# A change to a kernel

A Trainium2 kernel in Tile for eight cores. Each change is traced through the code before it is run; then its result is given, and at the end why.

## The inputs

From the reference program:

~~~python
D_MODEL = 1024
BATCH = 1
SEQ = 256
DEPTH = 2
GRID_W = 64
CTX_LEN = 256
EPS = 1e-6
N_HEADS = 8
Q_LORA = 384
KV_LORA = 256
QK_NOPE = 64
QK_ROPE = 32
V_HEAD = 64
ROPE_BASE = 10000.0
Q_BLOCK = 128
ATTN_SCALE = (QK_NOPE + QK_ROPE) ** -0.5
HY_WIDTH = 512
HY_EMB = 17
HY_FILTER_HIDDEN = 64
HY_DECAY_MIN = -math.log(1e-2) / 1.5
HY_DECAY_MAX = -math.log(1e-2) / 0.3
D_FF = 2816
N_EXPERTS = 8
TOP_K = 2
N_DENSE = (DEPTH + 1) // 2
N_MOE = DEPTH // 2
KV_START = Q_LORA
HY_START = KV_START + KV_LORA + QK_ROPE
GATE_START = HY_START + 3 * HY_WIDTH
IN_COLS = GATE_START + 2 * D_MODEL
kernel_name = 'hybrid_mla_hyena_moe_dit_trunk'
~~~

The reference program's inputs, by name, type and shape, before any split over the cores:

~~~text
x: bfloat16 [1, 256, 1024]
c: bfloat16 [1, 1024]
ctx: bfloat16 [1, 256, 1024]
c_ctx: bfloat16 [1024]
w_mod: bfloat16 [2, 1024, 6144]
b_mod: bfloat16 [2, 6144]
norm1_g: bfloat16 [2, 1024]
norm2_g: bfloat16 [2, 1024]
w_in: bfloat16 [2, 1024, 4256]
q_norm_g: bfloat16 [2, 384]
kv_norm_g: bfloat16 [2, 256]
w_uq: bfloat16 [2, 384, 768]
w_uk: bfloat16 [2, 256, 512]
w_uv: bfloat16 [2, 256, 512]
hy_short_w: bfloat16 [2, 3, 1536]
hy_short_b: bfloat16 [2, 1536]
hy_w1: bfloat16 [2, 17, 64]
hy_b1: bfloat16 [2, 64]
hy_w2: bfloat16 [2, 64, 64]
hy_b2: bfloat16 [2, 64]
hy_w3: bfloat16 [2, 64, 1024]
hy_freq: bfloat16 [2, 64]
hy_decay: bfloat16 [2, 2, 512]
hy_bias: bfloat16 [2, 512]
w_br_attn: bfloat16 [2, 512, 1024]
w_br_hy: bfloat16 [2, 512, 1024]
w_out: bfloat16 [2, 1024, 1024]
ffn_w_gate: bfloat16 [1, 1024, 2816]
ffn_w_up: bfloat16 [1, 1024, 2816]
ffn_w_down: bfloat16 [1, 2816, 1024]
moe_router: bfloat16 [1, 1024, 8]
moe_w_gate: bfloat16 [1, 8, 1024, 2816]
moe_w_up: bfloat16 [1, 8, 1024, 2816]
moe_w_down: bfloat16 [1, 8, 2816, 1024]
final_g: bfloat16 [1024]
~~~

## The kernel

This version passes the check below. Parts that the changes do not touch are left out, as marked.

~~~python
import math
import numpy as np
import concourse.bass as bass
from concourse import mybir
BF = mybir.dt.bfloat16
F16 = mybir.dt.float16
F32 = mybir.dt.float32
U32 = mybir.dt.uint32
ACT = mybir.ActivationFunctionType
ALU = mybir.AluOpType
AX = mybir.AxisListType
CORES = ("core_a", "core_b", "hbm")
GROUPS = [list(range(8))]
EPS = 1e-6
D = 1024
def input_shard_spec():
    return {
        "x": (None, CORES, None),
        "ctx": (None, CORES, None),
        "w_mod": (None, None, CORES),
        "b_mod": (None, CORES),
        "w_uq": (None, None, CORES),
# ... lines 23 to 33 left out
def _tables():
# ... lines 35 to 58 left out
    col = np.tile(np.arange(64, dtype=f32), 4)
# ... lines 60 to 98 left out
    h[0, 768:800] = 1
    t["pk16"] = np.ascontiguousarray(h[:, 128:576])
    t["ident"] = np.eye(128, dtype=np.float16)
    t["iota"] = np.tile(np.arange(256, dtype=f32)[None, :], (128, 1))
    t["eye8"] = np.eye(8, dtype=f32)
    return t
def kernel(tc, ins, outs):
    nc = tc.nc
    T = {k: nc.inline_tensor(v, name="tab_" + k) for k, v in _tables().items()}
    spid = nc.sync.partition_id()
    V, S, G, PE = nc.vector, nc.scalar, nc.gpsimd, nc.tensor
# ... lines 110 to 112 left out
    with stack:
        P = stack.enter_context(tc.sbuf_pool(name="p1", bufs=1))
        P2 = stack.enter_context(tc.sbuf_pool(name="p2", bufs=2))
        PS = stack.enter_context(tc.psum_pool(name="psmm", bufs=6))
        PT = stack.enter_context(tc.psum_pool(name="pstr", bufs=2))
        def sb(name, shape, dt=F32, tag=None, pool=P):
            return pool.tile(shape, dt, name=name, tag=tag or name)
        def mm_ps(name, shape=(128, 512)):
            return PS.tile(list(shape), F32, name=name, tag="mm")
        def tr_ps(name, shape, dt=F16):
            return PT.tile(list(shape), dt, name=name, tag="tr")
        adma = nc.scalar.dma_start
        hold = [None]
        def after(ins):
            hold[0] = ins.ins
        flight = []
        def dma(out, in_, slow=1, room=2.5):
            d = nc.sync.dma_start(out=out, in_=in_)
            sync = mybir.DependencyInfo(mybir.DependencyClass.Sync, mybir.DependencyReason.DATA)
            if hold[0] is not None:
                tc.add_manual_dep(d.ins, hold[0].name, sync, reason="bulk load behind the exchange")
            t = 0.0
            for i_, c_ in reversed(flight):
                if t >= room:
                    tc.add_manual_dep(d.ins, i_.name, sync, reason="few loads in flight")
                    break
                t += c_
            size = math.prod(out.shape) * (4 if out.dtype == F32 else 2)
            flight.append((d.ins, size * slow / 330e3))
            return d
        warm = sb("warm", [1, 8], F32)
        V.memset(warm[:], 0.0)
        S.activation(warm[:, 0:1], warm[:, 1:2], ACT.Silu)
        def table(func, ins):
            with tc.issue_after(ins.ins):
                S.activation(warm[:, 2:3], warm[:, 1:2], func)
        gdma = nc.gpsimd.dma_start
        rows = sb("rows", [64, 128], BF)
        rowb = sb("rowb", [32, 128], BF)
        cc_in = sb("cc_in", [128, 2, 8], BF)
        adma(out=cc_in[:, 0, :], in_=ins["c"].rearrange("o (p k) -> p (o k)", k=8))
        adma(out=cc_in[:, 1, :], in_=ins["c_ctx"].rearrange("(p k) -> p k", k=8))
        wmods, wlats, whgs, wuqs, wuks, wuvs, wbrs, wouts = {}, {}, {}, {}, {}, {}, {}, {}
        def load_wmod(l):
            wmods[l] = sb("wmod%d" % l, [128, 8, 768], BF, tag="wmod")
            wv = ins["w_mod"][l].rearrange("(p k) n -> p k n", k=8)
            return [lambda kk=kk: dma(out=wmods[l][:, kk:kk + 2, :], in_=wv[:, kk:kk + 2, :]) for kk in range(0, 8, 2)]
        for f in load_wmod(0):
            f()
        id16 = sb("id16", [128, 128], F16)
        adma(out=id16[:], in_=T["ident"][:, :])
        adma(out=rows[0:12, :], in_=ins["b_mod"].rearrange("l (i n) -> (l i) n", n=128))
        adma(out=rows[12:28, :], in_=ins["norm1_g"].rearrange("l (k p) -> (l k) p", p=128))
        for i, nm in enumerate(("hy_b1", "hy_b2", "hy_freq")):
            gdma(out=rows[28 + i:29 + i, :], in_=ins[nm].rearrange("(o l) k -> o (l k)", o=1))
        hw1 = sb("hw1", [17, 2, 64], BF)
        adma(out=hw1[:], in_=ins["hy_w1"].rearrange("l k n -> k l n"))
        zf = sb("zf", [17, 256], F32)
        adma(out=zf[:], in_=T["zfeat"][:, :])
        hw2 = sb("hw2", [128, 64], BF)
        adma(out=hw2[:], in_=ins["hy_w2"].rearrange("l k n -> (l k) n"))
        x2 = sb("x2", [128, 512])
        x2b = sb("x2b", [128, 512], BF, tag="tB")
        for s, nm in ((0, "x"), (1, "ctx")):
            for h in range(2):
                gdma(out=x2b[h * 64 + s * 32:h * 64 + s * 32 + 32, :],
                     in_=ins[nm][0][:, h * 512:(h + 1) * 512])
        gdma(out=rowb[0:16, :], in_=ins["norm2_g"].rearrange("l (k p) -> (l k) p", p=128))
        gdma(out=rowb[16:22, :], in_=ins["q_norm_g"].rearrange("l (k p) -> (l k) p", p=128))
        gdma(out=rowb[22:26, :], in_=ins["kv_norm_g"].rearrange("l (k p) -> (l k) p", p=128))
        ident = id16[:]
        k32 = sb("k32", [128, 264], F32)
        def load_win(l):
            wv = ins["w_in"][l].rearrange("(k p) n -> p k n", p=128)
            wl = sb("wlat%d" % l, [128, 8, 672], BF, tag="wlat")
            wlats[l] = wl
            return [lambda kk=kk: dma(out=wl[:, kk:kk + 2, :], in_=wv[:, kk:kk + 2, 0:672]) for kk in range(0, 8, 2)]
        def load_whg(l):
            wv = ins["w_in"][l].rearrange("(k p) n -> p k n", p=128)
            wh = sb("whg%d" % l, [128, 8, 448], BF, tag="whg")
            whgs[l] = wh
            return ([lambda g=g: dma(out=wh[:, :, g * 64:(g + 1) * 64],
                                     in_=wv[:, :, ds(spid * 64 + 672 + g * 512, 64)], slow=2) for g in range(3)]
                    + [lambda g=g: dma(out=wh[:, :, 192 + g * 128:192 + (g + 1) * 128],
                                       in_=wv[:, :, ds(spid * 128 + 2208 + g * 1024, 128)], slow=2) for g in (1, 0)])
        def load_attn(l):
            a = sb("wuqr%d" % l, [128, 3, 96], BF, tag="wuqr")
            dma(out=a[:], in_=ins["w_uq"][l].rearrange("(k p) n -> p k n", p=128))
            b = sb("wukvr%d" % l, [128, 2, 2, 64], BF, tag="wukvr")
            dma(out=b[:, 0], in_=ins["w_uk"][l].rearrange("(k p) n -> p k n", p=128))
            dma(out=b[:, 1], in_=ins["w_uv"][l].rearrange("(k p) n -> p k n", p=128))
            wuqs[l], wuks[l] = a, b
        def load_out(l):
            wb = sb("wbr%d" % l, [128, 8, 128], BF, tag="wbr")
            dma(out=wb[0:64], in_=ins["w_br_attn"][l].rearrange("(r p) n -> p r n", p=64), slow=2)
            dma(out=wb[64:128], in_=ins["w_br_hy"][l].rearrange("(r p) n -> p r n", p=64), slow=2)
            wbrs[l] = wb
            wo = sb("wout%d" % l, [128, 8, 1024], BF, tag="wout")
            wv = ins["w_out"][l].rearrange("(k p) n -> p k n", p=128)
            wouts[l] = wo
            return [lambda kk=kk: dma(out=wo[:, kk:kk + 1, :], in_=wv[:, kk:kk + 1, :]) for kk in range(8)]
        dma(out=k32[:], in_=T["pk32"][:, :])
        hw3 = sb("hw3", [128, 2, 64], BF)
# ... lines 216 to 218 left out
        for l in range(2):
            dma(out=hw3[l * 64:(l + 1) * 64], in_=ins["hy_w3"][l].rearrange("k (f c) -> k f c", f=2)[:, :, ds(spid * 64, 64)])
            dma(out=hdec[:, l], in_=ins["hy_decay"][l][:, ds(spid * 64, 64)].partition_broadcast(128))
        dftm = sb("dftm", [128, 2, 512], F16)
        wl0 = load_win(0)
        wl0[0]()
        wl0[1]()
        krow = sb("krow", [128, 64], F32)
        def load_mixer_small():
            dma(out=krow[64:128, :], in_=T["krow"][:, :, :].rearrange("c a b -> (c a) b")[ds(spid * 64, 64), :])
            for l in range(2):
                dma(out=hbias[:, l], in_=ins["hy_bias"][l][ds(spid * 64, 64)].partition_broadcast(128))
            dma(out=hsw[0:6], in_=ins["hy_short_w"].rearrange("l j (g c) -> (l j) g c", g=3)[:, :, ds(spid * 64, 64)])
            dma(out=hsw[6:8], in_=ins["hy_short_b"].rearrange("l (g c) -> l g c", g=3)[:, :, ds(spid * 64, 64)])
            dma(out=dftm[:], in_=T["dft"][:, :, :])
        k16 = sb("k16", [128, 448], F16)
        idftm = sb("idftm", [128, 4, 256], F16)
        ropeq = sb("ropeq", [128, 256], F32)
        fg = sb("fg", [128, 8, 704], BF, tag="ffnw")
        fgv = ins["ffn_w_gate"][0].rearrange("(k p) n -> p k n", p=128)
        fuv = ins["ffn_w_up"][0].rearrange("(k p) n -> p k n", p=128)
        fd = sb("fd", [128, 3, 1024], BF, tag="ffnd")
        iota = sb("iota", [128, 256], F32)
        selc = sb("selc", [128, 8], F32)
        rtr = sb("rtr", [128, 8, 8], BF)
        fing = sb("fing", [128, 256], BF)
        def load_hyena_consts():
            dma(out=idftm[:], in_=T["idft"][:, :, :])
        def load_ffn():
            for kk in range(0, 8, 4):
                dma(out=fg[:, kk:kk + 4, 0:352], in_=fgv[:, kk:kk + 4, :])
                dma(out=fg[:, kk:kk + 4, 352:704], in_=fuv[:, kk:kk + 4, :])
        def load_ffn_down():
            for i in range(2):
                dma(out=fd[:, i, :], in_=ins["ffn_w_down"][0][i * 128:(i + 1) * 128, :])
            dma(out=fd[0:96, 2, :], in_=ins["ffn_w_down"][0][256:352, :])
        def load_moe_small():
            dma(out=iota[:], in_=T["iota"][:, :])
            dma(out=selc[:], in_=T["eye8"][:, :].rearrange("a b -> (a b)")[ds(spid * 8, 8)].partition_broadcast(128))
            dma(out=rtr[:], in_=ins["moe_router"][0].rearrange("(k p) e -> p k e", p=128))
            for q in range(4):
                dma(out=fing[q * 32:(q + 1) * 32, :], in_=ins["final_g"][q * 256:(q + 1) * 256].partition_broadcast(32))
        moe_q = []
        def moe_load(n):
            for _ in range(n):
                if moe_q:
                    moe_q.pop(0)()
        prm = sb("prm", [128, 31], F32)
        prb = sb("prb", [128, 26], F32)
        pst = tr_ps("prm_ps", [128, 72], BF)
        ident_b = sb("ident_b", [128, 128], BF)
        V.tensor_copy(ident_b[:], ident)
        PE.transpose(pst[:, 0:31], rows[0:31, :], ident_b[0:31, 0:31])
        V.tensor_copy(prm[:], pst[:, 0:31])
        silc = sb("silc", [128, 8, 2], F16)
        S.activation(silc[:].rearrange("p k s -> p s k"), cc_in[:], ACT.Silu)
        def late_params():
            psb = tr_ps("prb_ps", [128, 72], BF)
            PE.transpose(psb[:, 0:26], rowb[0:26, :], ident_b[0:26, 0:26])
            V.tensor_copy(prb[:], psb[:, 0:26])
        def n1g(l):
            return prm[:, 12 + l * 8:20 + l * 8]
        def n2g(l):
            return prb[:, l * 8:(l + 1) * 8]
        cw_vx = sb("cw_vx", [128, 8], F32)
        cw_x0 = sb("cw_x0", [64, 8], F32)
        def conv_params():
            pst = tr_ps("cw_ps", [128, 16], BF)
            PE.transpose(pst[:, 0:8], hsw[:].rearrange("a g c -> a (g c)")[:, 0:128], ident_b[0:8, 0:8])
            PE.transpose(pst[0:64, 8:16], hsw[:].rearrange("a g c -> a (g c)")[:, 128:192], ident_b[0:8, 0:8])
            V.tensor_copy(cw_vx[:], pst[:, 0:8])
            V.tensor_copy(cw_x0[:], pst[0:64, 8:16])
        modt, grow = {}, {}
        def send(cc, sem, out, in_, pattern, sizes=None, kind="repeat"):
            return cc.remote_dma_broadcast_einops(out, in_, remote_sem=sem, sizes=sizes, **{kind: pattern})
        def mod_cols(l):
            ps = mm_ps("ad_ps", (128, 6, 2))
            mine = sb("admine%d" % l, [128, 6, 2], F32)
            for i in range(6):
                for k in range(8):
                    PE.matmul(ps[:, i, :], lhsT=wmods[l][:, k, i * 128:(i + 1) * 128], rhs=silc[:, k, :],
                              start=(k == 0), stop=(k == 7))
            last = V.tensor_tensor(mine[:], ps[:], prm[:, l * 6:l * 6 + 6].unsqueeze(2).to_broadcast([128, 6, 2]), ALU.add)
            ev = sb("adall%d" % l, [128, 8, 12], F32)
            return mine[:].rearrange("p a b -> p (a b)"), ev, last
        def mod_use(l, ev):
            evb = ev[:].rearrange("p r (i s) -> p (r i) s", s=2)
            for part in range(2):
                A = sb("moda%d%d" % (l, part), [128, 8, 2], F32)
                g = n1g(l) if part == 0 else n2g(l)
                b0 = part * 24
                V.scalar_tensor_tensor(A[:], evb[:, b0 + 8:b0 + 16, :], 1.0,
                                       g.unsqueeze(2).to_broadcast([128, 8, 2]), ALU.add, ALU.mult)
                modt[l, part] = (A, evb[:, b0:b0 + 8, :].unsqueeze(2))
            return evb
        def mod_gates(l, evb):
            res = []
            n = 2 if l == 0 else 1
            for i in range(2):
                gb = sb("gb", [128, 8, n, 32], F16, tag="gb")
                src = evb[:, 16 + 24 * i:24 + 24 * i, 0:n]
                V.tensor_scalar(gb[:], src.unsqueeze(3).to_broadcast([128, 8, n, 32]), 0.5 if i == 0 else 1.0, None, ALU.mult)
                gp = mm_ps("grow_ps")
                w = 512 if l == 0 else 256
                for k in range(8):
                    q, kk = (k // 4, k % 4) if l == 0 else (k // 2, k % 2)
                    m = n * 32
                    PE.matmul(gp[q * m:(q + 1) * m, kk * 128:(kk + 1) * 128], lhsT=gb[:, k].rearrange("p s t -> p (s t)"),
                              rhs=ident, start=True, stop=True, tile_position=(0, q * m))
                gt = sb("grow%d_%d" % (l, i), [128, w], F16, tag="g%s%d" % ("rs"[l], i))
                S.activation(gt[:], gp[:, 0:w], ACT.Copy)
                res.append(gt)
            grow[l] = res
        def allgather(out, in_, pattern, sizes=None):
            with tc.collective(replica_groups=GROUPS, shared_outs=[out], sems=1) as cc:
                (recv,) = cc.sems
                inc = cc.remote_dma_broadcast_einops(out, in_, remote_sem=recv, repeat=pattern, sizes=sizes)
                cc.wait_inc(recv, inc, acquire=[out])
        def alltoall(out, in_, pattern, sizes=None):
            with tc.collective(replica_groups=GROUPS, shared_outs=[out], sems=1) as cc:
                (recv,) = cc.sems
                inc = cc.remote_dma_broadcast_einops(out, in_, remote_sem=recv, rearrange=pattern, sizes=sizes)
                cc.wait_inc(recv, inc, acquire=[out])
# ... lines 342 to 347 left out
        def sin_of(fb, src_ps, b, fr, nm):
            MAG = 12582912.0
            a = fb[:, 0:256]
            V.tensor_scalar(a, src_ps, b, fr, ALU.add, ALU.mult)
            n_ = fb[:, 256:512]
            V.tensor_scalar(n_, a, 1.0 / (2 * math.pi), MAG, ALU.mult, ALU.add)
            V.tensor_scalar(n_, n_, MAG, 2 * math.pi, ALU.subtract, ALU.mult)
            V.tensor_tensor(a, a, n_, ALU.subtract)
            V.tensor_scalar(a, a, math.pi, -math.pi, ALU.min, ALU.max)
            o = fb[:, 512 + 256 * nm:768 + 256 * nm]
            return o, S.activation(o, a, ACT.Sin)
        def hyena_filters():
            fb = sb("fb", [128, 2048], F32, tag="agB")
            V.tensor_copy(hw1f[:], hw1[:].rearrange("p l n -> p (l n)"))
            for l in range(2):
                V.tensor_copy(hw2f[l * 64:(l + 1) * 64, l * 64:(l + 1) * 64], hw2[l * 64:(l + 1) * 64, :])
            ps = mm_ps("f1", (128, 256))
            PE.matmul(ps[:], lhsT=hw1f[:], rhs=zf[:], start=True, stop=True)
            h1, _ = sin_of(fb, ps[:], prm[:, 28:29], prm[:, 30:31], 0)
            ps = mm_ps("f2", (128, 256))
            PE.matmul(ps[:], lhsT=hw2f[:], rhs=h1, start=True, stop=True)
            h2, sin2 = sin_of(fb, ps[:], prm[:, 29:30], prm[:, 30:31], 1)
            w3 = fb[:, 1024:1152]
            V.tensor_copy(w3, hw3[:].rearrange("p a b -> p (a b)"))
            dabs = fb[:, 512:768].rearrange("p (l n) -> p l n", l=2)
            kf = fb[:, 1152:1664]
            kk = kf.rearrange("p (l i n) -> p l i n", l=2, i=2)
            with tc.issue_after(sin2.ins):
                S.activation(dabs, hdec[:].rearrange("p l a b -> p l (a b)"), ACT.Abs)
                for i in range(2):
                    S.activation(kk[:, :, i, :], dabs, ACT.Exp, scale=k32[:, 259 + i:260 + i])
            return fb, h2, w3, kf, kk
        def hyena_spectra(fb, h2, w3, kf, kk):
            for l in range(2):
                ps = mm_ps("f3", (128, 256))
                for i in range(2):
                    PE.matmul(ps[:, i * 128:(i + 1) * 128], lhsT=h2[l * 64:(l + 1) * 64, i * 128:(i + 1) * 128],
                              rhs=w3[l * 64:(l + 1) * 64, :], start=True, stop=True)
                V.tensor_tensor(kk[:, l], kk[:, l], ps[:].rearrange("p (i n) -> p i n", i=2), ALU.mult)
            V.memset(kk[0:1, :, 0, 64:128], 0.0)
            ka = fb[:, 0:256].bitcast(F16)
            S.activation(ka, kf, ACT.Abs)
            kav = ka.rearrange("p (l i n) -> p l i n", l=2, i=2)
            ps = mm_ps("f4", (128, 2, 128))
            for i in range(2):
                PE.matmul(ps[:], lhsT=ones16[:], rhs=kav[:, :, i, :], start=(i == 0), stop=(i == 1))
            rn1 = fb[:, 1664:1920].rearrange("p (l f c) -> p l f c", l=2, f=2)
            rn = fb[:, 1920:2048].rearrange("p (l c) -> p l c", l=2)
            V.tensor_copy(rn1, ps[:].rearrange("p l (f c) -> p l f c", f=2))
            V.tensor_tensor(rn, rn1[:, :, 0], rn1[:, :, 1], ALU.add)
            V.reciprocal(rn, rn)
            k4 = kf.rearrange("p (l m c) -> p l m c", l=2, m=4)
            V.tensor_tensor(k4, k4, rn.unsqueeze(2).to_broadcast([128, 2, 4, 64]), ALU.mult)
            sd = sb("sd", [128, 2, 2, 2, 64], F16)
            kv = kf.rearrange("p (l i f c) -> p (l i) f c", l=2, i=2, f=2)
            for q, op in enumerate((ALU.add, ALU.subtract)):
                V.tensor_tensor(sd[:, q].rearrange("p l i c -> p (l i) c"), kv[:, :, 0, :], kv[:, :, 1, :], op)
            ps = mm_ps("f5", (128, 4, 2, 64))
            for ft in range(4):
                for i in range(2):
                    PE.matmul(ps[:, ft], lhsT=dftm[:, i, ft * 128:(ft + 1) * 128],
                              rhs=sd[:, 0 if ft < 2 else 1, :, i, :], start=(i == 0), stop=(i == 1))
            pn = mm_ps("f6", (1, 2, 64))
            for i in range(2):
                PE.matmul(pn[:], lhsT=dftm[:, i, 256:257], rhs=sd[:, 0, :, i, :], start=(i == 0), stop=(i == 1))
            p1 = sb("fp1", [128, 2, 2, 64], F32)
            p2 = sb("fp2", [128, 2, 2, 64], F32)
            p4 = sb("fp4", [128, 2, 2, 64], F32)
            V.tensor_tensor(p1[:], ps[:, 0:2], hbias[:].unsqueeze(1).to_broadcast([128, 2, 2, 64]), ALU.add)
            V.tensor_copy(p2[:], ps[:, 2:4])
            V.memset(p2[0:1, 0], 0.0)
            G.tensor_copy(p4[:], p1[:])
            V.tensor_tensor(p4[0:1, 0], pn[:], hbias[0:1], ALU.add)
            for l in range(2):
                filt[l] = (p1[:, :, l, :], p2[:, :, l, :], p4[:, :, l, :])
        I32 = mybir.dt.int32
        def rsqrt4(src, eps, nm):
            w = sb("rq" + nm, [128, 8], F32, tag="rq", pool=P2)
            x, x4, y, t, z, t2, z2 = (w[:, i:i + 1] for i in range(7))
            V.tensor_scalar(x, src, eps, None, ALU.add)
            V.tensor_scalar(x4, src, eps, 0.25, ALU.add, ALU.mult)
            V.tensor_scalar(y.bitcast(I32), x.bitcast(I32), -0.5, float(0x5F3759DF), ALU.mult, ALU.add)
            V.scalar_tensor_tensor(t, y, x, y, ALU.mult, ALU.mult)
            V.scalar_tensor_tensor(z, t, -3.0, y, ALU.add, ALU.mult)
            V.scalar_tensor_tensor(t2, z, x4, z, ALU.mult, ALU.mult)
            V.scalar_tensor_tensor(z2, t2, -3.0, z, ALU.add, ALU.mult)
            return z2
        def row_rstd(xt, width, pair, nm):
            junk = sb("junk", [128, 512], BF, tag="tA")
            ss = sb("ss" + nm, [128, 1], F32)
            S.activation(junk[:, 0:width], xt, ACT.Square, accum_out=ss[:])
            ps = mm_ps("ss_ps", (128, 1))
            PE.matmul(ps[:], lhsT=pair, rhs=ss[:], start=True, stop=True)
            return rsqrt4(ps[:], D * EPS, nm)
        def norm_pre(nm):
            r = row_rstd(x2[:], 512, k32[:, 0:128], nm)
            xn = sb("xn", [128, 512], F16, tag="xn")
            V.tensor_scalar(xn[:], x2[:], r, 8.0, ALU.mult, ALU.mult)
            pt = tr_ps("xnT", [128, 4, 128])
            for j in range(4):
                PE.transpose(pt[:, j, :], xn[:, j * 128:(j + 1) * 128], ident)
            return pt
        def norm_T(l, part, pt):
            A, ev = modt[l, part]
            hl = sb("hl", [128, 8, 64], F16, tag="hl")
            ptv = pt[:].rearrange("c j (h s t) -> c h j s t", h=2, s=2)
            tmp = sb("hltmp", [128, 8, 2, 32], F32, tag="tB")
            fin = []
            for h in range(2):
                hs_ = slice(h * 4, (h + 1) * 4)
                V.tensor_tensor(tmp[:, hs_], ptv[:, h], A[:, hs_].unsqueeze(3).to_broadcast([128, 4, 2, 32]), ALU.mult)
                fin.append(V.tensor_tensor(hl[:, hs_].rearrange("p k (s t) -> p k s t", s=2), tmp[:, hs_],
                                           ev[:, hs_, 0, :].unsqueeze(3).to_broadcast([128, 4, 2, 32]), ALU.add))
            return hl, fin
        attw = {}
        def attn_weights(l):
            wq = sb("wqx%d" % l, [128, 3, 128], F16, tag="wqx")
            for j in range(3):
                g = prb[:, 16 + l * 3 + j:17 + l * 3 + j]
                V.tensor_scalar(wq[:, j, 0:96], wuqs[l][:, j, :], g, None, ALU.mult)
            V.tensor_copy(wq[:, :, 96:112], wq[:, :, 80:96])
            V.tensor_copy(wq[:, :, 112:128], wq[:, :, 64:80])
            wkv = sb("wkv%d" % l, [128, 2, 2, 64], F16, tag="wkv")
            for j in range(2):
                g = prb[:, 22 + l * 2 + j:23 + l * 2 + j]
                V.tensor_scalar(wkv[:, :, j, :], wuks[l][:, :, j, :], g, None, ALU.mult)
            attw[l] = (wq, wkv)
        def mixer(l, w, pt):
            nq = 2 if l == 0 else 1
            TW = 64 if l == 0 else 32
            NT = 8 * TW
            W = nq * 256
            hT = sb("hT%d" % l, [128, 8, 8, TW], F16, tag="agA")
            LT = sb("LT%d" % l, [128, 8, 384], F16, tag="agL")
            hl, fin = norm_T(l, 0, pt)
            src = hl
            if l == 1:
                src = sb("hl1", [128, 8, 32], F16)
                fin[1] = S.activation(src[:], hl[:, :, 0:32], ACT.Copy)
            cc_ = tc.collective(replica_groups=GROUPS, shared_outs=[hT[:], LT[:]], sems=2)
            cc = cc_.__enter__()
            inc = send(cc, cc.sems[0], hT[:].rearrange("p r k t -> p r (k t)"),
                       src[:].rearrange("p k t -> p (k t)"), "R p f -> S p R f")
            w["hT"](fin[1])
            cc.wait_inc(cc.sems[0], inc, acquire=[hT[:]])
            lat = mm_ps("lat", (128, 384))
            for k in range(8):
# ... lines 495 to 503 left out
            t1 = sb("kr1", [128, 32], F32, tag="kr1")
            t2 = sb("kr2", [128, 32], F32, tag="kr2")
            V.tensor_tensor(t1[64:128], lat[64:128, 256:288], krow[64:128, 0:32], ALU.mult)
            V.tensor_tensor(t2[64:128, 0:16], lat[64:128, 272:288], krow[64:128, 32:48], ALU.mult)
            V.tensor_tensor(t2[64:128, 16:32], lat[64:128, 256:272], krow[64:128, 48:64], ALU.mult)
            G.memset(st[64:128, 256:320], 0.0)
            V.tensor_tensor(st[64:128, 320:384].rearrange("p (a b) -> p a b", a=2),
# ... lines 511 to 520 left out
            inc = send(cc, cc.sems[1], LT[:], lt[:], "R p f -> S p R f")
            cc.wait_inc(cc.sems[1], inc, acquire=[LT[:]])
            cc_.__exit__(None, None, None)
            w["LT"](lti)
            wh = whgs[l]
            hTv = hT[:].rearrange("p r k (s t) -> p k s r t", t=32)
            def proj(c0, m):
                ps = mm_ps("proj")
                for k in range(8):
                    PE.matmul(ps[0:m, 0:W], lhsT=wh[:, k, c0:c0 + m], rhs=hTv[:, k],
                              start=(k == 0), stop=(k == 7))
                return ps
# ... lines 533 to 545 left out
            OC = sb("OC%d" % l, [128, 8, W], F16, tag="agB")
# ... lines 547 to 568 left out
            YY = sb("YY", [128, 4, 2, 64], F16, tag="YY")
            ta = sb("ya", [128, 2, 2, 64], F32, tag="ya")
            tb = sb("yb", [128, 2, 2, 64], F32, tag="yb")
            tc_ = sb("yc", [128, 2, 2, 64], F32, tag="tA")
            td = sb("yd", [128, 2, 2, 64], F32, tag="sg")
            def bc(p_):
                return p_.unsqueeze(2).to_broadcast([128, 2, nq, 64])
# ... lines 576 to 615 left out
                dg = sb("dg", [128, 128], F16, tag="dg", pool=P2)
# ... lines 617 to 648 left out
            cc_.__exit__(None, None, None)
            w["att"](oi)
            w["gates"]()
            mT = sb("mT%d" % l, [128, 8, TW], F16, tag="mT")
            m1 = sb("m1", [128, 512], F32, tag="tA")
            m2 = sb("m2", [128, 512], F32, tag="tB")
            mR = sb("mR%d" % l, [128, 8, TW], F16, tag="mR")
            ph = mm_ps("ph")
            pa = mm_ps("pa")
# ... lines 658 to 660 left out
            for s in range(nq):
# ... lines 662 to 665 left out
                mi = V.tensor_tensor(mT[:, :, s * 32:(s + 1) * 32], m1[:, sl].rearrange("p (r t) -> p r t", r=8),
                                     m2[:, sl].rearrange("p (r t) -> p r t", r=8), ALU.add)
            alltoall(mR[:], mT[:], "R p S f -> S p R f")
            w["mR"](mi)
            mix = mm_ps("mix")
            ncol = 512 if l == 0 else 256
            for k in range(8):
                for h in range(1024 // ncol):
                    PE.matmul(mix[h * TW:(h + 1) * TW, 0:ncol], lhsT=mR[:, k, :],
                              rhs=wouts[l][:, k, h * ncol:(h + 1) * ncol], start=(k == 0), stop=(k == 7),
                              tile_position=(0, h * TW))
            xr = x2 if l == 0 else x1
            tmp = sb("rtmp", [128, 512], F32, tag="tA")
            V.tensor_tensor(tmp[:, 0:ncol], mix[:, 0:ncol], grow[l][0][:], ALU.mult)
            V.tensor_tensor(xr[:], xr[:], tmp[:, 0:ncol], ALU.add)
        x1 = sb("x1", [128, 256], F32)
        wgv = ins["moe_w_gate"][0, 0].rearrange("(k p) n -> p k n", p=128)
# ... lines 683 to 687 left out
        def queue_group(t_):
            g = nxt[0]
            nxt[0] += 1
            wgu[g] = t_
            for a, wv in ((0, wgv), (1, wuv_)):
                for kk in (0, 4):
                    moe_q.append(lambda a=a, wv=wv, kk=kk: dma(
                        out=t_[:, a, kk:kk + 4], in_=wv[:, kk:kk + 4, g * 256:(g + 1) * 256]))
        def queue_down(t_, n):
            for i in range(n):
                f = nxt[1]
                if f >= 22:
                    return
                nxt[1] += 1
                wdt[f] = t_[:, i * 1024:(i + 1) * 1024]
                moe_q.append(lambda f=f: dma(out=wdt[f], in_=wdv[:, f, :]))
        def gview(ap):
            return ap.rearrange("p (a k n) -> p a k n", a=2, k=8)
        for g in range(4):
            queue_group(gview(sb("wgu%d" % g, [128, 4096], BF)[:]))
        mine, ev, last = mod_cols(0)
        V.tensor_copy(x2[:], x2b[:])
        pt0 = norm_pre("n10")
        fparts = hyena_filters()
        allgather(ev[:], mine, "R p f -> S p R f")
        late_params()
        evb0 = mod_use(0, ev)
        after(last)
        wl0[2]()
        wl0[3]()
        load_mixer_small()
        wh0 = load_whg(0)
        for f in wh0[0:3]:
            f()
        def l0_hT(i_):
            after(i_)
            for f in wh0[3:5]:
                f()
            load_attn(0)
            load_hyena_consts()
            dma(out=k16[:], in_=T["pk16"][:, :])
            dma(out=ropeq[:], in_=T["ropeq"][:, :])
        def l0_LT(i_):
            after(i_)
            wo0.extend(load_out(0))
            for f in load_win(1):
                f()
            moe_load(4)
            conv_params()
            hyena_spectra(*fparts)
            with tc.issue_after(i_.ins):
                attn_weights(0)
        wo0 = []
        def l0_hy(i_):
            after(i_)
            for f in wo0[0:4]:
                f()
            moe_load(2)
        def l0_att(i_):
            after(i_)
            for f in wo0[4:8]:
                f()
        def l0_mR(i_):
            after(i_)
            load_ffn()
            load_ffn_down()
            for f in load_wmod(1):
                f()
        mixer(0, dict(hT=l0_hT, LT=l0_LT, conv=lambda: None, hy=l0_hy, att=l0_att, mR=l0_mR, gates=lambda: mod_gates(0, evb0)), pt0)
        hl, fin = norm_T(0, 1, norm_pre("n20"))
        h2T = sb("h2T", [128, 8, 8, 64], F16, tag="agA")
        with tc.collective(replica_groups=GROUPS, shared_outs=[h2T[:]], sems=2) as cc:
            for hh in range(2):
                inc = send(cc, cc.sems[hh], h2T[:, :, hh * 4:hh * 4 + 4, :].rearrange("p r k t -> p r (k t)"),
                           hl[:, hh * 4:hh * 4 + 4, :].rearrange("p k t -> p (k t)"), "R p f -> S p R f")
                cc.wait_inc(cc.sems[hh], inc, acquire=[h2T[:, :, hh * 4:hh * 4 + 4, :]])
        after(fin[1])
        for f in load_whg(1):
            f()
        load_attn(1)
        wo1 = load_out(1)
        for f in wo1:
            f()
        load_moe_small()
        moe_load(100)
        act = sb("fact", [128, 3, 4, 8, 16], BF, tag="th")
        for ft in range(3):
            m = 128 if ft < 2 else 96
            pg = mm_ps("pg")
            pu = mm_ps("pu")
            for kh in range(2):
                for o_, ps in ((0, pg), (352, pu)):
                    for k in range(kh * 4, kh * 4 + 4):
                        PE.matmul(ps[0:m], lhsT=fg[:, k, o_ + ft * 128:o_ + ft * 128 + m], rhs=h2T[:, :, k, :],
                                  start=(k == 0), stop=(k == 7))
            sg = sb("sg", [128, 512], F32, tag="sg")
            si = S.activation(sg[0:m], pg[0:m], ACT.Silu)
            acti = V.tensor_tensor(act[0:m, ft].rearrange("p i r t -> p r i t"),
                            sg[0:m].rearrange("p (r i t) -> p r i t", r=8, i=4),
# ... lines 787 to 789 left out
        YR = sb("YR", [128, 4, 2, 512], BF, tag="agC")
# ... lines 791 to 793 left out
        for h in range(2):
            for i in range(4):
                ps = mm_ps("dn")
                for ft in range(3):
                    m = 128 if ft < 2 else 96
                    PE.matmul(ps[:], lhsT=act[0:m, ft, i].rearrange("p r t -> p (r t)"), rhs=fd[0:m, ft, h * 512:(h + 1) * 512],
                              start=(ft == 0), stop=(ft == 2))
                if i % 2 == 0:
                    yi = V.tensor_copy(y0[:, i, h, :], ps[:])
                else:
                    S.activation(y0[:, i, h, :], ps[:], ACT.Copy)
            inc = send(cc, cc.sems[h], YR[:, :, h, :], y0[:, :, h, :], "R (S p) i n -> S (R p) i n", sizes=dict(i=4),
                       kind="rearrange")
            cc.wait_inc(cc.sems[h], inc, acquire=[YR[:, :, h, :]])
        cc_.__exit__(None, None, None)
        after(yi)
        mine, ev1, last = mod_cols(1)
        allgather(ev1[:], mine, "R p f -> S p R f")
        with tc.issue_after(yi.ins):
            attn_weights(1)
        for h in range(2):
            for i in range(4):
                PE.matmul(fo[h * 64:(h + 1) * 64, :], lhsT=k16[:, i * 64:64 + i * 64], rhs=YR[:, i, h, :],
                          start=(i == 0), stop=(i == 3), tile_position=(0, h * 64))
        tmp = sb("rtmp", [128, 512], F32, tag="tA")
        V.tensor_tensor(tmp[:], fo[:], grow[0][1][:], ALU.mult)
        V.tensor_tensor(x2[:], x2[:], tmp[:], ALU.add)
        pt1 = norm_pre("n11")
        evb1 = mod_use(1, ev1)
        tw = sb("wgu4", [128, 6144], BF, tag="wmod")
        queue_group(gview(tw[:, 0:4096]))
# ... lines 825 to 829 left out
        def l1_hT(i_):
            after(i_)
            moe_load(4)
        def l1_LT(i_):
            after(i_)
            t_ = sb("wd_wlat", [128, 5120], BF, tag="wlat")
            queue_group(gview(t_[:, 0:4096]))
            queue_down(t_[:, 4096:5120], 1)
            moe_load(8)
        def l1_hy(i_):
            after(i_)
            moe_load(6)
            for q in range(4):
                h = q // 2
                V.tensor_copy(x1[q * 32:(q + 1) * 32, :], x2[h * 64:h * 64 + 32, (q % 2) * 256:(q % 2 + 1) * 256])
        def l1_att(i_):
            after(i_)
            queue_group(gview(sb("wgu7", [128, 4096], BF, tag="agA")[:]))
            queue_group(gview(sb("wgu9", [128, 4096], BF, tag="y0")[:]))
            queue_down(sb("wd_whg", [128, 3072], BF, tag="whg")[:], 3)
            moe_load(6)
        def l1_mR(i_):
            after(i_)
            moe_load(8)
        mixer(1, dict(hT=l1_hT, LT=l1_LT, conv=lambda: None, hy=l1_hy, att=l1_att, mR=l1_mR, gates=lambda: mod_gates(1, evb1)), pt1)
        queue_group(gview(sb("wgu8", [128, 4096], BF, tag="agC")[:]))
        queue_down(sb("wd_agL", [128, 3072], BF, tag="agL")[:], 3)
        queue_group(gview(sb("wgu10", [128, 4096], BF, tag="agB")[:]))
        queue_down(sb("wd_out", [128, 8192], BF, tag="wout")[:], 8)
        queue_down(sb("wd_th", [128, 2048], BF, tag="th")[:], 2)
        XA = sb("XA", [128, 2, 1024], F16, tag="mr4")
        CM = sb("CM", [128, 2, 8], F32)
        r = row_rstd(x1[:], 256, k32[:, 128:256], "n21")
        xn = sb("xn1", [128, 256], F16)
        xi = V.tensor_scalar(xn[:], x1[:], r, 8.0, ALU.mult, ALU.mult)
        cc_ = tc.collective(replica_groups=GROUPS, shared_outs=[XA[:], CM[:]], sems=2)
        cc = cc_.__enter__()
        inc = 0
        for q in range(4):
            inc += send(cc, cc.sems[0], XA[:, :, q * 256:(q + 1) * 256], xn[q * 32:(q + 1) * 32, :],
                        "R (i p) n -> S (R p) i n", sizes=dict(i=2))
        cc.wait_inc(cc.sems[0], inc, acquire=[XA[:]])
        after(xi)
        moe_load(4)
        A2, ev2 = modt[1, 1]
        pt = tr_ps("xn1T", [128, 2, 128])
        for j in range(2):
            PE.transpose(pt[:, j, :], xn[:, j * 128:(j + 1) * 128], ident)
        hl2 = sb("hl2", [128, 4, 2, 32], F16)
        ta = sb("hl2t", [128, 4, 2, 32], F32, tag="tB")
        ptv = pt[:].rearrange("c j (q t) -> c q j t", q=4)
        av = A2[:, :, 0].rearrange("p (q j) -> p q j", j=2)
        bv = ev2[:, :, 0, 0].rearrange("p (q j) -> p q j", j=2)
        V.tensor_tensor(ta[:], ptv, av.unsqueeze(3).to_broadcast([128, 4, 2, 32]), ALU.mult)
        V.tensor_tensor(hl2[:], ta[:], bv.unsqueeze(3).to_broadcast([128, 4, 2, 32]), ALU.add)
        lg = mm_ps("lg", (32, 8))
# ... lines 886 to 905 left out
        cmi = V.tensor_tensor(cm[:], cmb[:, 0], cmb[:, 1], ALU.add)
        inc = send(cc, cc.sems[1], CM[:], cm[:], "R (i p) e -> S (R p) i e", sizes=dict(i=2))
        cc.wait_inc(cc.sems[1], inc, acquire=[CM[:]])
        cc_.__exit__(None, None, None)
        after(cmi)
        moe_load(100)
        CMs = sb("CMs", [128, 2, 8], F32)
        V.tensor_tensor(CMs[:], CM[:], selc[:].unsqueeze(1).to_broadcast([128, 2, 8]), ALU.mult)
# ... lines 914 to 919 left out
        pos = mm_ps("pos", (128, 2))
        PE.matmul(pos[:, 0:1], lhsT=k16[:, 320:448], rhs=msk[:, 0:1], start=True, stop=True)
        PE.matmul(pos[:, 1:2], lhsT=k16[:, 320:448], rhs=msk[:, 1:2], start=True, stop=False)
        PE.matmul(pos[:, 1:2], lhsT=ones16[:], rhs=msk[:, 0:1], start=False, stop=True)
        poss = sb("poss", [128, 2], F32)
        V.tensor_copy(poss[:], pos[:, 0:2])
        cnt = sb("cnt", [1, 1], mybir.dt.int32)
        yo = [sb("yo0", [128, 2, 512], BF, tag="idftm"), sb("yo1", [128, 2, 512], BF, tag="x2")]
        def moe_hidden(s0, n, nm):
            oh = sb("oh", [128, 2, 96], F16, tag="oh")
            ohw = sb("ohw", [128, 2, 96], F16, tag="ohw")
# ... lines 931 to 974 left out
        def moe_sum(fo, MRh, h):
            for q in (2 * h, 2 * h + 1):
                for i in range(2):
                    PE.matmul(fo[q * 32:(q + 1) * 32, :], lhsT=k16[:, 256 + i * 32:288 + i * 32],
                              rhs=MRh[:, i, (q % 2) * 256:(q % 2 + 1) * 256], start=(i == 0), stop=(i == 1), tile_position=(0, q * 32))
        ohT0, ma0 = moe_hidden(0, 96, "a")
# ... lines 981 to 986 left out
        ET = mybir.EngineType
        cval = nc.values_load(cnt[0:1, 0:1], min_val=0, max_val=256)
        MR = [sb("MR0", [128, 2, 512], BF, tag="tA"), sb("MR1", [128, 2, 512], BF, tag="sg")]
        cc_ = tc.collective(replica_groups=GROUPS, shared_outs=[MR[0][:], MR[1][:]], sems=2)
        cc = cc_.__enter__()
        for h in range(2):
            moe_down(ohT0, ma0, 96, h)
            inc = send(cc, cc.sems[h], MR[h][:], yo[h][:], "R (S p) i n -> S (R p) i n", sizes=dict(i=2), kind="rearrange")
            cc.wait_inc(cc.sems[h], inc, acquire=[MR[h][:]])
        cc_.__exit__(None, None, None)
        with tc.If(cval > 96):
            for s0 in (96, 176):
# ... lines 999 to 1014 left out
                ohT = sb("ohTb", [128, 2, 128], F16, tag="ohTb")
                pt = tr_ps("ohTp2", [128, 2, 128])
                for i in range(2):
                    PE.transpose(pt[0:n, i, :], ohw[:, i, :], ident)
                V.tensor_copy(ohT[0:n], pt[0:n])
                mb = sb("mactb", [128, 22, 80], F16, tag="mactb")
                for g in range(11):
# ... lines 1022 to 1024 left out
                    sg = sb("msg2", [80, 256], F32, tag="msg", pool=P2)
                    S.activation(sg[:], pg[:, 0, :], ACT.Silu)
                    at = sb("mat", [80, 256], F16, tag="mat")
                    V.tensor_tensor(at[:], sg[:], pg[:, 1, :], ALU.mult)
                    pt = tr_ps("matT", [128, 2, 80])
                    for f in range(2):
                        PE.transpose(pt[:, f, :], at[:, f * 128:(f + 1) * 128], ident[0:80, 0:80])
                    V.tensor_copy(mb[:, 2 * g:2 * g + 2, :], pt[:])
                for h in range(2):
                    moe_down(ohT, mb, n, h)
                    MR2 = sb("MR2", [128, 2, 512], BF, tag="tB")
                    alltoall(MR2[:], yo[h][:], "R (S p) i n -> S (R p) i n", sizes=dict(i=2))
                    f2 = mm_ps("fo2", (128, 256))
                    moe_sum(f2, MR2, h)
                    hp_ = slice(h * 64, (h + 1) * 64)
                    t2 = sb("rtmp2", [128, 256], F32, tag="zT2")
                    V.tensor_tensor(t2[hp_], f2[hp_], grow[1][1][hp_], ALU.mult)
                    V.tensor_tensor(x1[hp_], x1[hp_], t2[hp_], ALU.add)
        fo = mm_ps("fo1", (128, 256))
        for h in range(2):
            moe_sum(fo, MR[h], h)
        tmp = sb("rtmpf", [128, 256], F32, tag="rf")
        V.tensor_tensor(tmp[:], fo[:], grow[1][1][:], ALU.mult)
        V.tensor_tensor(x1[:], x1[:], tmp[:], ALU.add)
        r = row_rstd(x1[:], 256, k32[:, 128:256], "nf")
        ob = sb("ob", [128, 256], BF)
        tmp = sb("rtmpo", [128, 512], F32, tag="tA")
        V.tensor_scalar(tmp[:, 0:256], x1[:], r, 8.0, ALU.mult, ALU.mult)
        V.tensor_tensor(ob[:], tmp[:, 0:256], fing[:], ALU.mult)
        OA = sb("OA", [128, 2, 1024], BF, tag="mr4")
        with tc.collective(replica_groups=GROUPS, shared_outs=[OA[:]], sems=1) as cc:
            (recv,) = cc.sems
            inc = 0
            for q in range(4):
                inc += cc.remote_dma_broadcast_einops(OA[:, :, q * 256:(q + 1) * 256], ob[q * 32:(q + 1) * 32, :],
                                                      remote_sem=recv, repeat="R (i p) n -> S (R p) i n", sizes=dict(i=2))
            cc.wait_inc(recv, inc, acquire=[OA[:]])
        ov = outs[0][0].rearrange("(r i p) n -> i r p n", i=2, p=16)
# ... lines 1063 to 1065 left out
~~~

## The check

Each version is built for the chip and then run in the instruction-level simulator with its race detector on. The run must end, and the outputs must be finite and agree with the reference within bounds. A version can fail by a data race, a semaphore race, a deadlock, NaN or inf, wrong values, a read of memory that it has not written, or a refusal by the build. The simulator fills memory that was never written with NaN and refuses most reads of bytes that still belong to an earlier tile. Tile gives a tile its slot at its first write; tiles of one tag take their slots in the order in which the code first writes them, while other ready work may be reordered; a deadlock over slots is found when the kernel is built. The race detector takes semaphore waits and drains, with what follows from them, as order. Queue order serves between TensorE's matmuls and transposes, except in the row-tile case below; on another engine it does not order a compute instruction's write after an earlier compute instruction's read, whatever the distance. It also counts as data races, when nothing orders them, two engines on one PSUM bank and 32-partition quadrant, reads included; two matmuls from different row tiles of one tiling mode into one bank and quadrant; and two Pool instructions in which different Q7 cores both read or both write the same 16 partitions, the cores being counted from each operand's start partition. A wait on an engine's compute instruction covers its earlier compute instructions. Most reads of SBUF or PSUM bytes last written under another tensor's name are refused, padding included.

## Change 1, to the kernel above

~~~diff
--- before.py
+++ after.py
@@ -142,13 +142,16 @@
             return d
         warm = sb("warm", [1, 8], F32)
         V.memset(warm[:], 0.0)
-        S.activation(warm[:, 0:1], warm[:, 1:2], ACT.Silu)
         def table(func, ins):
             with tc.issue_after(ins.ins):
                 S.activation(warm[:, 2:3], warm[:, 1:2], func)
         gdma = nc.gpsimd.dma_start
         rows = sb("rows", [64, 128], BF)
         rowb = sb("rowb", [32, 128], BF)
+        zf = sb("zf", [17, 256], F32)
+        adma(out=zf[:], in_=T["zfeat"][:, :])
+        hw1 = sb("hw1", [17, 2, 64], BF)
+        adma(out=hw1[:], in_=ins["hy_w1"].rearrange("l k n -> k l n"))
         cc_in = sb("cc_in", [128, 2, 8], BF)
         adma(out=cc_in[:, 0, :], in_=ins["c"].rearrange("o (p k) -> p (o k)", k=8))
         adma(out=cc_in[:, 1, :], in_=ins["c_ctx"].rearrange("(p k) -> p k", k=8))
@@ -160,17 +163,15 @@
         for f in load_wmod(0):
             f()
         id16 = sb("id16", [128, 128], F16)
-        adma(out=id16[:], in_=T["ident"][:, :])
+        for i, nm in enumerate(("hy_b1", "hy_b2", "hy_freq")):
+            gdma(out=rows[28 + i:29 + i, :], in_=ins[nm].rearrange("(o l) k -> o (l k)", o=1))
+        gdma(out=id16[:], in_=T["ident"][:, :])
         adma(out=rows[0:12, :], in_=ins["b_mod"].rearrange("l (i n) -> (l i) n", n=128))
         adma(out=rows[12:28, :], in_=ins["norm1_g"].rearrange("l (k p) -> (l k) p", p=128))
-        for i, nm in enumerate(("hy_b1", "hy_b2", "hy_freq")):
-            gdma(out=rows[28 + i:29 + i, :], in_=ins[nm].rearrange("(o l) k -> o (l k)", o=1))
-        hw1 = sb("hw1", [17, 2, 64], BF)
-        adma(out=hw1[:], in_=ins["hy_w1"].rearrange("l k n -> k l n"))
-        zf = sb("zf", [17, 256], F32)
-        adma(out=zf[:], in_=T["zfeat"][:, :])
         hw2 = sb("hw2", [128, 64], BF)
-        adma(out=hw2[:], in_=ins["hy_w2"].rearrange("l k n -> (l k) n"))
+        ld = adma(out=hw2[:], in_=ins["hy_w2"].rearrange("l k n -> (l k) n"))
+        with tc.issue_after(ld.ins):
+            S.activation(warm[:, 0:1], warm[:, 1:2], ACT.Silu)
         x2 = sb("x2", [128, 512])
         x2b = sb("x2b", [128, 512], BF, tag="tB")
         for s, nm in ((0, "x"), (1, "ctx")):
@@ -230,7 +231,6 @@
                 dma(out=hbias[:, l], in_=ins["hy_bias"][l][ds(spid * 64, 64)].partition_broadcast(128))
             dma(out=hsw[0:6], in_=ins["hy_short_w"].rearrange("l j (g c) -> (l j) g c", g=3)[:, :, ds(spid * 64, 64)])
             dma(out=hsw[6:8], in_=ins["hy_short_b"].rearrange("l (g c) -> l g c", g=3)[:, :, ds(spid * 64, 64)])
-            dma(out=dftm[:], in_=T["dft"][:, :, :])
         k16 = sb("k16", [128, 448], F16)
         idftm = sb("idftm", [128, 4, 256], F16)
         ropeq = sb("ropeq", [128, 256], F32)
@@ -440,12 +440,14 @@
             PE.matmul(ps[:], lhsT=pair, rhs=ss[:], start=True, stop=True)
             return rsqrt4(ps[:], D * EPS, nm)
         def norm_pre(nm):
+            xn = sb("xn", [128, 512], F16, tag="xn")
             r = row_rstd(x2[:], 512, k32[:, 0:128], nm)
-            xn = sb("xn", [128, 512], F16, tag="xn")
-            V.tensor_scalar(xn[:], x2[:], r, 8.0, ALU.mult, ALU.mult)
-            pt = tr_ps("xnT", [128, 4, 128])
+            V.tensor_copy(xn[:], x2[:])
+            dg = sb("dgn", [128, 128], F16)
+            V.tensor_scalar(dg[:], ident, r, 8.0, ALU.mult, ALU.mult)
+            pt = tr_ps("xnT", [128, 4, 128], F32)
             for j in range(4):
-                PE.transpose(pt[:, j, :], xn[:, j * 128:(j + 1) * 128], ident)
+                PE.matmul(pt[:, j, :], lhsT=xn[:, j * 128:(j + 1) * 128], rhs=dg[:], start=True, stop=True)
             return pt
         def norm_T(l, part, pt):
             A, ev = modt[l, part]
@@ -705,36 +707,36 @@
             return ap.rearrange("p (a k n) -> p a k n", a=2, k=8)
         for g in range(4):
             queue_group(gview(sb("wgu%d" % g, [128, 4096], BF)[:]))
+        fparts = hyena_filters()
         mine, ev, last = mod_cols(0)
         V.tensor_copy(x2[:], x2b[:])
         pt0 = norm_pre("n10")
-        fparts = hyena_filters()
         allgather(ev[:], mine, "R p f -> S p R f")
-        late_params()
         evb0 = mod_use(0, ev)
         after(last)
         wl0[2]()
         wl0[3]()
         load_mixer_small()
         wh0 = load_whg(0)
-        for f in wh0[0:3]:
-            f()
         def l0_hT(i_):
             after(i_)
-            for f in wh0[3:5]:
+            for f in wh0[0:3]:
                 f()
+            dma(out=dftm[:], in_=T["dft"][:, :, :])
             load_attn(0)
-            load_hyena_consts()
-            dma(out=k16[:], in_=T["pk16"][:, :])
             dma(out=ropeq[:], in_=T["ropeq"][:, :])
         def l0_LT(i_):
             after(i_)
+            load_hyena_consts()
+            for f in wh0[3:5]:
+                f()
+            dma(out=k16[:], in_=T["pk16"][:, :])
             wo0.extend(load_out(0))
             for f in load_win(1):
                 f()
             moe_load(4)
+            late_params()
             conv_params()
-            hyena_spectra(*fparts)
             with tc.issue_after(i_.ins):
                 attn_weights(0)
         wo0 = []
@@ -753,7 +755,7 @@
             load_ffn_down()
             for f in load_wmod(1):
                 f()
-        mixer(0, dict(hT=l0_hT, LT=l0_LT, conv=lambda: None, hy=l0_hy, att=l0_att, mR=l0_mR, gates=lambda: mod_gates(0, evb0)), pt0)
+        mixer(0, dict(hT=l0_hT, LT=l0_LT, conv=lambda: hyena_spectra(*fparts), hy=l0_hy, att=l0_att, mR=l0_mR, gates=lambda: mod_gates(0, evb0)), pt0)
         hl, fin = norm_T(0, 1, norm_pre("n20"))
         h2T = sb("h2T", [128, 8, 8, 64], F16, tag="agA")
         with tc.collective(replica_groups=GROUPS, shared_outs=[h2T[:]], sems=2) as cc:
@@ -769,7 +771,7 @@
         for f in wo1:
             f()
         load_moe_small()
-        moe_load(100)
+        moe_load(6)
         act = sb("fact", [128, 3, 4, 8, 16], BF, tag="th")
         for ft in range(3):
             m = 128 if ft < 2 else 96
@@ -807,6 +809,7 @@
             cc.wait_inc(cc.sems[h], inc, acquire=[YR[:, :, h, :]])
         cc_.__exit__(None, None, None)
         after(yi)
+        moe_load(100)
         mine, ev1, last = mod_cols(1)
         allgather(ev1[:], mine, "R p f -> S p R f")
         with tc.issue_after(yi.ins):
@@ -847,7 +850,7 @@
             queue_group(gview(sb("wgu7", [128, 4096], BF, tag="agA")[:]))
             queue_group(gview(sb("wgu9", [128, 4096], BF, tag="y0")[:]))
             queue_down(sb("wd_whg", [128, 3072], BF, tag="whg")[:], 3)
-            moe_load(6)
+            moe_load(4)
         def l1_mR(i_):
             after(i_)
             moe_load(8)
@@ -870,7 +873,7 @@
                         "R (i p) n -> S (R p) i n", sizes=dict(i=2))
         cc.wait_inc(cc.sems[0], inc, acquire=[XA[:]])
         after(xi)
-        moe_load(4)
+        moe_load(3)
         A2, ev2 = modt[1, 1]
         pt = tr_ps("xn1T", [128, 2, 128])
         for j in range(2):
@@ -1037,13 +1040,13 @@
                     f2 = mm_ps("fo2", (128, 256))
                     moe_sum(f2, MR2, h)
                     hp_ = slice(h * 64, (h + 1) * 64)
-                    t2 = sb("rtmp2", [128, 256], F32, tag="zT2")
+                    t2 = sb("rtmp2", [128, 256], F32, tag="yb")
                     V.tensor_tensor(t2[hp_], f2[hp_], grow[1][1][hp_], ALU.mult)
                     V.tensor_tensor(x1[hp_], x1[hp_], t2[hp_], ALU.add)
         fo = mm_ps("fo1", (128, 256))
         for h in range(2):
             moe_sum(fo, MR[h], h)
-        tmp = sb("rtmpf", [128, 256], F32, tag="rf")
+        tmp = sb("rtmpf", [128, 256], F32, tag="ya")
         V.tensor_tensor(tmp[:], fo[:], grow[1][1][:], ALU.mult)
         V.tensor_tensor(x1[:], x1[:], tmp[:], ALU.add)
         r = row_rstd(x1[:], 256, k32[:, 128:256], "nf")
~~~

### Trace

1. The hunks, in order.
 - Preamble: the `warm` Silu moves behind the `hw2` load (`ld`). The `zf` and `hw1` loads move first on the Scalar queue. `id16` and the three `hy_*` rows are loaded from the GpSimd queue.
 - `load_mixer_small` loses the `dftm` load.
 - `norm_pre`: `xn` becomes a plain fp16 copy of `x2`, a new tile `dgn` [128,128] F16 is added, `xnT` becomes F32, and four transposes become four matmuls.
 - Startup: `hyena_filters()` moves above `mod_cols(0)`. `late_params()` leaves its place before `mod_use(0, ev)`. `wh0[0:3]`, `wh0[3:5]`, `dftm`, `idftm` and `k16` loads shift between hooks. `late_params()` now sits in `l0_LT`, and `hyena_spectra` leaves it.
 - The `mixer(0, ...)` call: `conv` now runs `hyena_spectra(*fparts)`.
 - `moe_load` counts: 100 to 6 with a new 100 after `after(yi)`, 6 to 4 in `l1_att`, 4 to 3 after `xi`.
 - Tags: `rtmp2` goes to `yb`, `rtmpf` goes to `ya`.

2. Preamble. `warm[:, 1:2]` is still written by `V.memset(warm[:], 0.0)` before the Silu reads it. `ld` is a Scalar-queue DMA and the Silu runs on the same engine, so the edge of `issue_after` points backward. `rows[0:31]` is still filled by `rows[0:12]`, `rows[12:28]` and `28 + i` for i = 0, 1, 2. `id16` is written before `V.tensor_copy(ident_b[:], ident)` in code order, and Tile draws that dependency whichever queue carries the DMA. No byte loses its writer here.

3. `norm_pre`, operands. `dg` is `ident` times `r` (a [128,1] scalar) times 8.0, so dg[p,t] = 8·r[p] for p = t and 0 elsewhere. The matmul gives out[c,t] = Σp xn[p, 128j+c]·dg[p,t] = 8·r[t]·x2[t, 128j+c], which is what the scaled transpose gave. The operands are F16 in SBUF and the output is F32 in PSUM, which is legal.

4. `norm_pre`, PSUM. `xnT` is 4·128·4 = 2048 bytes, exactly one bank, so the `tr` slot does not grow. Do four matmuls with `start=True` in one bank destroy each other? The Trainium skill's PSUM page says that `first_mm` clears written-bits over the bank, not data. Each j is a whole group on its own 128 columns: j = 0 writes 0..127, j = 3 writes 384..511. Nothing accumulates later, so all four blocks survive. `norm_T` reads it through `ptv` on VectorE with a single PSUM tensor, so that read is legal too.

5. `norm_pre`, slots. `xn` is named before `row_rstd`, but its first write is the `tensor_copy` after it; the slot follows the write. `dgn` has its own tag with one buffer, reused by calls "n10", "n20" and "n11", each read by its own four matmuls before the next write. The growth is 256 bytes per partition, and the two tags `zT2` and `rf` lose uses of 1024 bytes each.

6. `hyena_filters()` before `mod_cols(0)`. It reads `hw1`, `hw2`, `zf`, `prm[:, 28:31]`, `hw3`, `hdec` and `k32`. All have writers printed earlier, except the parts of `hw1f`, `hw2f` and `hdec` set up in left-out lines, which the change does not move. The `mm` tag rotates f1, f2, ad_ps, ss_ps over six slots, and each is evacuated.

7. `late_params()` after its move. Who writes `prb`, and who reads it first? The only printed writer is in `late_params`: `V.tensor_copy(prb[:], psb[:, 0:26])`. The readers are `n2g(l)`, returning `prb[:, l * 8:(l + 1) * 8]`, and `attn_weights` with `prb[:, 16 + ...]` and `prb[:, 22 + ...]`. `attn_weights(0)` comes after `late_params()` within `l0_LT`, so that reader is served.

8. The other reader is `mod_use`: `g = n1g(l) if part == 0 else n2g(l)`. For `mod_use(0, ev)`, part 0 takes `prm[:, 12:20]`, which is written. Part 1 takes `prb[:, 0:8]` as `g.unsqueeze(2).to_broadcast([128, 8, 2])` in `V.scalar_tensor_tensor(A[:], ..., ALU.add, ALU.mult)`.

9. Code order of the changed startup is: `allgather(ev[:], ...)`, then `evb0 = mod_use(0, ev)`, then the hook definitions, then `mixer(0, ...)`. Inside `mixer`, `norm_T` runs, then `w["hT"](fin[1])`, then, after the second exchange, `w["LT"](lti)`, which calls `late_params()`. So the read of `prb[:, 0:8]` is traced before the sole write. Could the scheduler put the write first? Tile builds dependencies from the traced order: a later write must follow an earlier read as a write-after-read. Nothing makes the read wait for the write.

10. Could another call fill `prb` earlier? The old call stood directly between `allgather` and `mod_use`, and the hunk deletes it. The lines from there to `mixer(0, ...)` are all printed and hold no second call. `prb = sb("prb", ...)` allocates without writing. So `prb` has no written bytes, nor even a slot, when the `moda01` product reads it. Were the read to proceed, it would take NaN into `A` for part 1, which the second `norm_T(0, 1, ...)` multiplies in.

11. `hyena_spectra` in `conv`. `fb` holds tag `agB` until its last use, and `OC` of layer 0 takes the same tag. The place of the `conv` call is left out (533 to 545 or later), so whether it precedes the first write of `OC` is not decided here. The inputs are placed in time: `dftm` in `l0_hT`, `hbias` in `load_mixer_small`.

12. Moved loads. `wh0[3:5]`, `idftm` and `k16` are issued in `l0_LT`, which runs before `wh = whgs[l]` and `proj`. The left-out lines 495 to 503 could hold another `k16` reader; that is unseen.

13. `moe_load` counts. Sixteen entries are queued at first; 4 + 2 are taken in layer 0, 6 next, and `moe_load(100)` takes the last 4 before `wgu4` is queued. The later cut of 2 leaves its entries for the `moe_load(8)` of `l1_mR`, the cut of 1 leaves its entry for the final `moe_load(100)`, and the queue stays first-in first-out.

14. Tags `ya` and `yb`: those tiles are 2·2·64·4 = 1024 bytes, equal to 256 F32 values, so `rtmpf` and `rtmp2` fit. Both are written before being read, `rtmp2` on rows `hp_` only and read on the same rows.

15. Weighing. Steps 7 to 10 give a certain fault on every schedule: `mod_use(0, ev)` reads `prb` before its only write. It lies ahead of the layer-0 mixer; the undecided `agB` question of step 11, one of slots, would be settled earlier, when the kernel is built. The form is a read of never-written memory; NaN downstream would be its consequence. The forecast is a failure by an unwritten read.

Verdict before the run: it reads memory that it has not written, or goes out of bounds (chance of passing: 3 in 100).

### Result

The version read memory that it had not written, or went out of bounds.

~~~text
concourse.bass_interp.WorkerFailure: Worker process crashed during simulation: 1 (exit code 1), 2 (exit code 1), 3 (exit code 1), 4 (exit code 1), 8 (exit code 1)
Worker 1 raised RuntimeError: Attempt to read data for sbuf tensor prb_168 (id: 35) accessed memory that's uninitialized
(The other workers' errors are in this exception's `raised`, and on stderr.)
~~~

## Trying a fix

Steps 8 to 10 found it: `prb_168` is the tile `prb`, unwritten when `mod_use(0, ev)` reads `prb[:, 0:8]`. The repair puts `late_params()` ahead of that call; its one writer then also serves `attn_weights(0)`, so the call in `l0_LT` goes.

~~~diff
--- before.py
+++ after.py
@@ -713,4 +713,5 @@
         pt0 = norm_pre("n10")
         allgather(ev[:], mine, "R p f -> S p R f")
+        late_params()
         evb0 = mod_use(0, ev)
         after(last)
@@ -736,5 +737,4 @@
                 f()
             moe_load(4)
-            late_params()
             conv_params()
             with tc.issue_after(i_.ins):
~~~

The transpose of `rowb` and the copy into `prb` now precede every reader in code order. `prb_ps` is again the third `tr` tile, after `prm_ps` and `xnT`, as in the passing kernel, so no new slot is needed. The risk is one that the first fault may have hidden: a left-out reader of `k16` ahead of its later load. It rests on unseen lines, and passing is the likelier outcome. Chance of passing: 77 in 100.

The patched version passed the check.

The pass confirms that calling `late_params()` before `mod_use(0, ev)` gives `prb` its bytes in time; the patched version was not run on a chip. This cures the fault and switches nothing off. It gives up one part of the change, the later place of `late_params()`, and so puts its transpose and copy back at the start. Deleting the call in `l0_LT` was not tested alone.

## Why change 1 failed

The deciding rule comes from the check's text: a version can fail by a read of memory that it has not written, and VectorE's read of `prb` was refused as such. Dependencies follow the traced order, so a write traced later can at most wait for the read. In the original kernel the `late_params()` between `allgather` and `mod_use(0, ev)` protected this read.

A chip would be harmed, by the code's order: leftover SBUF bytes would serve as `norm2_g` in layer 0 (not run).

The trace in hindsight. Steps 7 to 10 decided it: one printed writer, a read traced ahead of it, and no other call of `late_params()` between. One phrase in step 10 is loose: "nor even a slot". The program was built, and the simulator met the read as one of uninitialized memory, so in the built program the tile had a place; what it lacked at the read was written bytes. The recounted numbers hold: 16 entries, then 4 + 2, 6 and the last 4 leave none; `xnT` is 2048 bytes. Step 11 rested on left-out lines, the place of the `conv` call; the patched version keeps `hyena_spectra` there and passes, which settles that doubt for the check. Step 12's unseen `k16` reader is settled likewise.

To carry over. When a call that fills a parameter tile is moved later, list every reader of that tile, helpers such as `n2g` included, and check that each is traced after the new place or has its bytes from another write traced before it.
